# A change to a kernel

A Trainium2 kernel in raw Bass. Each change is traced through the code before it is run; then its result is given, and at the end why.

## The inputs

From the reference program:

~~~python
D_MODEL = 1024
BATCH = 1
SEQ = 1024
DEPTH = 1
DEC_BATCH = 1
DEC_SEQ = 32
PAST_LEN = 256
CHUNK = 64
QBLK = 128
H_A = 4
HD_A = 64
W_A = H_A * HD_A
H_I = 4
D_I = 32
TOPK_MAX = 256
H_B = 4
DK_B = 48
DV_B = 96
W_B = H_B * DV_B
GATE_RANK = 16
GLA_TAU = 16.0
H_C = 4
HD_C = 96
W_C = H_C * HD_C
CONV_W = 4
D_MIX = W_A + W_B + W_C
N_EXPERTS = 16
N_GROUPS = 4
EXPERTS_PER_GROUP = N_EXPERTS // N_GROUPS
TOP_K_EXPERTS = 2
D_EXPERT = 256
ALPHA = float((2 * DEPTH) ** 0.25)
BETA = float((8 * DEPTH) ** -0.25)
LN_EPS = 1e-5
_IN_SIZES = (W_A, W_A, W_A, H_I * D_I, D_I, H_I, H_B * DK_B, H_B * DK_B, W_B, W_B, GATE_RANK, W_C, W_C, W_C)
P_IN = sum(_IN_SIZES)
_IN_SPLITS = tuple(int(s) for s in np.cumsum(_IN_SIZES)[:-1])
F32 = jnp.float32
kernel_name = 'hybrid_dsa_gla_mlstm_moe_stream_step'
~~~

The reference program's inputs, by name, type and shape:

~~~text
x_prompt: float32 [1, 1024, 1024]
x_sample: float32 [1, 32, 1024]
cache_k: float32 [1, 1, 256, 4, 64]
cache_v: float32 [1, 1, 256, 4, 64]
cache_kidx: float32 [1, 1, 256, 32]
state_gla: float32 [1, 1, 4, 48, 96]
state_mlstm_C: float32 [1, 1, 4, 96, 96]
state_mlstm_n: float32 [1, 1, 4, 96]
state_mlstm_m: float32 [1, 1, 4]
state_conv: float32 [1, 1, 3, 384]
ln0_g: float32 [1024]
ln0_b: float32 [1024]
w_in: float32 [1, 1024, 3252]
w_gla_a2: float32 [1, 16, 192]
b_gla_a: float32 [1, 192]
g_gla: float32 [1, 384]
conv_w: float32 [1, 4, 384]
conv_b: float32 [1, 384]
w_mq: float32 [1, 4, 96, 96]
w_mk: float32 [1, 4, 96, 96]
w_if: float32 [1, 1152, 8]
b_if: float32 [1, 8]
g_mlstm: float32 [1, 384]
w_out: float32 [1, 1024, 1024]
ln1_g: float32 [1, 1024]
ln1_b: float32 [1, 1024]
w_router: float32 [1024, 16]
b_router: float32 [16]
w_exp_gate: float32 [1, 16, 1024, 256]
w_exp_up: float32 [1, 16, 1024, 256]
w_exp_down: float32 [1, 16, 256, 1024]
ln2_g: float32 [1, 1024]
ln2_b: float32 [1, 1024]
~~~

## The kernel

This version passes the check below. Parts that the changes do not touch are left out, as marked.

~~~python
import concourse.bass as bass
from concourse import mybir
from contextlib import ExitStack
import math
F32 = mybir.dt.float32
U32 = mybir.dt.uint32
I32 = mybir.dt.int32
ALU = mybir.AluOpType
ACT = mybir.ActivationFunctionType
AX = mybir.AxisListType
D = 1024
KD = D // 128
SEQ, SMP, PAST = 1024, 32, 256
NPT = SEQ // 128
NT = NPT + 1
CHUNK = 64
H = 4
HA, WA = 64, 256
DI = 32
TOPK_P = min(256, SEQ // 4)
TOPK_S = min(256, (PAST + SMP) // 4)
DK, DV, WB = 48, 96, 384
RANK, TAU = 16, 16.0
HC, WC, CW = 96, 384, 4
P_IN = 3 * WA + H * DI + DI + H + 2 * H * DK + 2 * WB + RANK + 3 * WC
NE, NG, EPG, FF = 16, 4, 4, 256
# ... lines 27 to 36 left out
CUTS = [0, 512, 932, 1316, 1700, 2100, 2484, 2868, P_IN]
NCUT = len(CUTS) - 1
WCUT = max(b - a for a, b in zip(CUTS, CUTS[1:]))
def tokens(t):
    return 128 if t < NPT else SMP
def keys(t):
    return 128 * (t + 1) if t < NPT else PAST + SMP
def selects(t):
    return keys(t) > (TOPK_P if t < NPT else TOPK_S)
def score_units(t):
    if not selects(t):
        return []
    return [(h, a, min(512, keys(t) - a)) for a in range(0, keys(t), 512) for h in range(H)]
def units_before(t):
    return sum(len(score_units(u)) for u in range(t))
# ... lines 52 to 59 left out
    def S(name):
        if name not in sems:
            sems[name] = nc.alloc_semaphore(name)
        return sems[name]
# ... lines 64 to 68 left out
def build(nc, a, o):
    ctx = ExitStack()
    with ctx:
# ... lines 72 to 79 left out
        before = keep("before", [128, NT, 2])
        gatew = keep("gatew", [128, NT, 2])
        ps = [ctx.enter_context(nc.psum_tensor(f"bank_pair{i}", [128, 1024], F32)) for i in range(4)]
        ones = keep("ones", [128, 128])
        chosen_sum = keep("chosen_sum", [128, NE])
        trunk(nc, a, o, ident, ones, chosen_sum, expert, before, gatew, ps, x1_d, slot_d)
        experts(nc, a, o, ident, ones, chosen_sum, expert, before, gatew, ps, x1_d, slot_d, eo_d, em_d)
SLOTS_T = 18
ORDER = [0, 1, 7, 4, 5, 2, 3, 6]
def weave(strands):
    for _ in range(SLOTS_T):
        for strand in strands:
            next(strand, None)
    for strand in strands:
# ... lines 94 to 99 stand in the diff
NWIN = 3
def prob_slot(h, v):
    return 2 * h + 1 + v
# ... lines 103 to 111 left out
def use(t, what, which):
    return 2 + sum(len(bank_uses(u)) for u in range(t)) + bank_uses(t).index((what, which))
def trunk(nc, a, o, ident, ones, chosen_sum, expert, before, gatew, ps, x1_d, slot_d):
    ctx = ExitStack()
    S = semaphores(nc, ctx)
    x0_d = nc.dram_tensor("x0_rows", [TOKENS, D], F32, kind="Internal").ap()
    with ctx:
# ... lines 119 to 121 left out
        upper_x = sb("upper_x", [128, 128])
# ... lines 123 to 134 left out
        ln1g, ln1b = sb("ln1g", [128, D]), sb("ln1b", [128, D])
        ggla, gml = sb("ggla", [128, WB]), sb("gml", [128, WC])
        a2b = sb("a2b", [RANK + 1, H * DK])
        cw, cb = sb("cw", [HC, H, CW]), sb("cb", [HC, H])
        wmq, wmk = sb("wmq", [HC, H, HC]), sb("wmk", [HC, H, HC])
        wif = sb("wif", [HC, 3 * H, 2 * H])
        bif = sb("bif", [128, 2 * H])
        wr, br = sb("wr", [128, KD, NE]), sb("br", [128, NE])
# ... lines 143 to 146 left out
        zw = sb("zw", [128, 2, H])
# ... lines 148 to 158 left out
        vc = sb("vc", [128, 2, WA])
        qT = sb("qT", [128, 2, 2, 128])
        qiT = sb("qiT", [128, 128])
        rel = sb("rel", [128, 2, 512])
        score = sb("score", [128, 2, SEQ])
# ... lines 164 to 166 left out
        cach = lm[:, 0:2 * (WA + H * DI)].rearrange("p (b w) -> p b w", b=2)
        x1 = lm
        pT = sb("pT", [128, 2, 4, 128])
        y = sb("y", [128, D])
        yT = sb("yT", [128, KD, 128])
        idx8 = sb("idx8", [128, 8], U32)
        slots_i = sb("slots_i", [128, NT, 2], I32)
        small = sb("small", [128, 288])
# ... lines 175 to 186 left out
        ccx = sb("ccx", [HC, H, CW - 1 + 128])
# ... lines 188 to 197 left out
        scv = small[0:HC, 100:100 + H * (CW - 1)].rearrange("p (h j) -> p h j", h=H)
        Z = [ps[0][:, 0:512], ps[0][:, 512:1024]]
# ... lines 200 to 206 stand in the diff
        STAT1, MV1, RSTD1, NB1 = 16, 28, 30, 31
        AMAX, ANEG, ASUM, AINV = 32, 36, 40, 44
        GMS, GRSTD = 52, 56
        GATES, LF, LNT, GI, DEN, EM, REC, MMS, MRSTD = 60, 68, 72, 76, 80, 84, 88, 92, 96
        RS, RSEL, RPAIR, RGS, RTOP, RF = 112, 128, 144, 168, 176, 184
        RIN, RSELM, RO, RSUM, RSCR = 192, 208, 224, 256, 272
        sm = lambda n, i, w=1: small[0:n, i:i + w]
        h4 = lambda bank, p, n: bank[0:p, :].rearrange("p (h n) -> p h n", h=H)[:, :, 0:n]
        zbank = lambda i: Z[i % 2]
        def tile_strands(f_attend, f_route, f_recur, f_project, f_select):
            weave([f_project(0)])
            for t in range(NT + 2):
                weave([strand(u) for strand, u in ((f_attend, t - 1), (f_route, t - 2), (f_recur, t), (f_project, t + 1),
                                                   (f_select, t)) if 0 <= u < NT])
        def nothing(t):
# ... lines 222 to 224 left out
        def _(sp):
            def load_x(t):
# ... lines 227 to 230 left out
                src = a["x_prompt"][0, 128 * t:128 * t + n] if t < NPT else a["x_sample"][0]
                sp.dma_start(x0[0:n, t % 2, :], src).then_inc(S(f"x_loaded{t % 2}"), 16)
            def project(t):
# ... lines 234 to 238 left out
                for s in range(SLOTS_T):
                    if half < 2 * NCUT:
                        i, j = 2 * NCUT * t + half, ORDER[half // 2]
                        k0, c0, c1 = KD // 2 * (half % 2), CUTS[j], CUTS[j + 1]
                        if i >= NWIN:
                            before_t, before_half = divmod(i - NWIN, 2 * NCUT)
                            if before_half % 2:
                                sp.wait_ge(S("p_ps"), use(before_t, "cut", before_half // 2) + 1)
                            else:
                                sp.wait_ge(S("half_cuts"), (i - NWIN) // 2 + 1)
                        sp.dma_start(win[:, i % NWIN, :, 0:c1 - c0],
# ... lines 250 to 255 stand in the diff
                    if s == 8:
                        sp.wait_ge(S("p_copied"), use(t, "cut", 1) + 1)
                        sp.dma_start(kout[0, 0, r0:r0 + n].rearrange("s h d -> s (h d)"), zqk[0:n, WA:2 * WA]).then_inc(S("kv_stored"), 16)
                        sp.dma_start(vout[0, 0, r0:r0 + n].rearrange("s h d -> s (h d)"), va[0:n, t, :]).then_inc(S("kv_stored"), 16)
                        sp.dma_start(iout[0, 0, r0:r0 + n], zix[0:n, H * DI:H * DI + DI]).then_inc(S("kv_stored"), 16)
                    if s == 15 and t >= NPT - 1:
                        sp.wait_ge(S("p_copied"), use(t, "cut", ORDER.index(5)) + 1)
# ... lines 263 to 266 left out
            def attend(t):
# ... lines 268 to 299 left out
        def _(pool):
            G = nc.gpsimd
            n_step = [0]
            def step(ins):
                n_step[0] += 1
                ins.then_inc(S("pool_step"), 1)
                pool.wait_ge(S("pool_step"), n_step[0])
# ... lines 307 to 332 left out
            def constants():
# ... lines 334 to 356 left out
                G.tensor_scalar(mid_s[:], upper[0:SMP, 0:SMP], half_s[:, 0:1], None, ALU.subtract).then_inc(S("consts"), 1)
# ... lines 358 to 361 left out
                pool.dma_start(cS["s"][:, :, 0:HC], a["state_mlstm_C"][0, 0].rearrange("h d e -> d h e")).then_inc(S("states_loaded"), 16)
                with nc.allow_non_contiguous_dma("a column of the state"):
                    pool.dma_start(cS["s"][:, :, HC], a["state_mlstm_n"][0, 0].rearrange("h d -> d h")).then_inc(S("states_loaded"), 16)
                    for h in range(H):
                        pool.dma_start(scv[:, h, :], a["state_conv"][0, 0][:, HC * h:HC * h + HC].rearrange("j d -> d j")).then_inc(S("states_loaded"), 16)
                pool.dma_start(slot_d.rearrange("(p n) one -> p (n one)", p=128), zeros_i).then_inc(S("slots_cleared"), 16)
            def attend(t):
                n = tokens(t)
                for s in range(SLOTS_T):
                    if s == 13:
                        if t == 0:
                            pool.wait_ge(S("vec_loaded"), 16 * N_VEC)
# ... lines 374 to 388 stand in the diff
                        for k in range(2):
                            pool.indirect_dma_start(
                                out=slot_d, out_offset=bass.IndirectOffsetOnAxis(ap=slots_i[0:n, t, k:k + 1], axis=0),
                                in_=tok_id[0:n, t:t + 1], in_offset=None).then_inc(S("ids_stored"), 16)
                            pool.wait_ge(S("ids_stored"), 16 * (2 * t + k + 1))
                    yield
            def recur(t):
                n = tokens(t)
                for s in range(SLOTS_T):
                    if s == 2:
                        if t == 0:
                            pool.wait_ge(S("vec_loaded"), 16 * N_VEC)
# ... lines 401 to 405 left out
                    if s == 13:
# ... lines 407 to 410 left out
                        G.tensor_tensor(y[0:n, WA:WA + WB], yb[0:n], eg[0:n], ALU.mult).then_inc(S("yb_ready"), 1)
# ... lines 412 to 414 left out
                    if s == 15:
                        pool.wait_ge(S("yc_normed"), t + 1)
# ... lines 417 to 426 stand in the diff
            tile_strands(attend, route, recur, project, nothing)
            pool.wait_ge(S("x1_stored"), 16 * NT)
            pool.wait_ge(S("ids_stored"), 32 * NT)
        @block.scalar
        def _(act):
            A = nc.scalar
            n_step = [0]
            def step(ins):
                n_step[0] += 1
# ... lines 436 to 459 stand in the diff
                for out, in_ in copies:
                    last = copy(out, in_)
                last.then_inc(S("p_copied"), 1)
            def ln0(t):
                xt = x0[0:tokens(t), t % 2, :]
                act.wait_ge(S("ln0_scale"), t + 1)
                A.activation(xt, xt, ACT.Identity, bias=sm(tokens(t), NB0), scale=sm(tokens(t), RSTD0)).then_inc(S("x_normed"), 1)
# ... lines 467 to 491 left out
            def project(t):
                n = tokens(t)
                kdst, kidst, r0 = (kT, kiT, 128 * t) if t < NPT else (kTs, kiTs, PAST)
                units = score_units(t)
                for s in range(SLOTS_T):
# ... lines 497 to 518 left out
                    for v in range(len(units)):
                        if SCORE_SLOT[v] == s:
                            h, k0, w = units[v]
# ... lines 522 to 529 left out
            def attend(t):
# ... lines 531 to 545 left out
                for s in range(SLOTS_T):
                    if s < 10:
                        for h, v in [(h, v) for h in range(H) for v in range(len(groups)) if prob_slot(h, v) == s]:
                            spread(h, v)
                    if s in (0, 2, 4, 6):
                        h = s // 2
# ... lines 552 to 571 stand in the diff
            def recur(t):
                n = tokens(t)
                m0t = m0[grp(t)]
# ... lines 575 to 581 stand in the diff
                    if s == 1:
                        act.wait_ge(S("vT_ps"), t + 1)
                        copy(mp[0:HC, :, 0:n], h4(RB, HC, n)).then_inc(S("vT_ready"), 1)
# ... lines 585 to 587 left out
                        act.wait_ge(S("p_copied"), use(t, "cut", NCUT - 1) + 1)
# ... lines 589 to 617 left out
                    if s == 9:
# ... lines 619 to 621 left out
                        if t == NPT:
                            act.wait_ge(S("states_loaded"), 16 * N_STATE)
# ... lines 624 to 630 left out
                        act.wait_ge(S("arg_ready"), t + 1)
                        A.activation(mw[0:n, :, 0:n], mw[0:n, :, 0:n], ACT.Exp).then_inc(S("w_ready"), 1)
                    if s == 13:
# ... lines 634 to 640 stand in the diff
            n_step = [0]
            def step(ins):
                n_step[0] += 1
                ins.then_inc(S("dve_step"), 1)
                dve.wait_ge(S("dve_step"), n_step[0])
            def tell(ins, name, value):
                ins.then_inc(S(name), 1)
                dve.wait_ge(S(name), value)
            TT, TS, STT = V.tensor_tensor, V.tensor_scalar, V.scalar_tensor_tensor
            def stats(src, n, stat, mv, out_sem):
# ... lines 651 to 653 left out
                TS(sm(n, mv + 1), sm(n, mv + 1), EPS, None, ALU.add).then_inc(S(out_sem), 1)
            def ln0(t):
                if t == 0:
                    dve.wait_ge(S("ident_ready"), 1)
                dve.wait_ge(S(f"x_loaded{t % 2}"), 16 * (t // 2 + 1))
                if t:
# ... lines 660 to 684 stand in the diff
            def select(t):
                n, K = tokens(t), keys(t)
                sc = score[0:n, t % 2, 0:K]
                if t < NPT:
                    corner = score[0:CHUNK, t % 2, K - CHUNK:K]
                rounds = (TOPK_P if t < NPT else TOPK_S) // 8 if selects(t) else 0
                for s in range(SLOTS_T):
# ... lines 692 to 697 stand in the diff
                            step(V.memset(corner, OUTSIDE if selects(t) else NEG))
                    for _ in range(rounds * sum(ROUNDS[:s + 1]) // sum(ROUNDS) - rounds * sum(ROUNDS[:s]) // sum(ROUNDS)):
                        step(V.max(top8[0:n], sc))
                        step(V.match_replace(sc, top8[0:n], sc, NEG))
                    if s == SLOTS_T - 1 and selects(t):
                        step(TS(sc, sc, NEG, NEG, ALU.not_equal, ALU.mult))
                    yield
            def attend(t):
                n, K = tokens(t), keys(t)
                ng = len(block_groups(t))
                for s in range(SLOTS_T):
                    if s in (0, 2, 4, 6):
# ... lines 710 to 720 left out
                        TS(sm(n, ANEG + h), sm(n, AMAX + h), -HA ** -0.5, None, ALU.mult).then_inc(S("lm_ready"), 1)
# ... lines 722 to 727 left out
                    if s == 13:
                        dve.wait_ge(S("x0_back"), 16 * (t + 1))
                        for c in range(2):
                            dve.wait_ge(S("wo_ps"), 2 * t + c + 1)
                            cs = slice(512 * c, 512 * c + 512)
# ... lines 733 to 744 stand in the diff
                n = tokens(t)
                sg, sel = sm(n, RS, NE), sm(n, RSEL, NE)
                g4 = lambda v: v.rearrange("p (g e) -> p g e", g=NG)
                dve.wait_ge(S("route_exp"), t + 1)
# ... lines 749 to 752 left out
                for d in (1, 2, 3):
                    ins = TT(pair[:, :, at:at + 4 - d], g4(sel)[:, :, 0:4 - d], g4(sel)[:, :, d:4], ALU.add)
# ... lines 755 to 767 left out
                for k in range(2):
                    ins = TS(sm(n, RO + NE * k, NE), iota16[0:n], expert[0:n, t, k:k + 1], None, ALU.is_equal)
                step(ins)
                tell(TT(sm(n, RSUM, NE), sm(n, RO, NE), sm(n, RO + NE, NE), ALU.add), "chosen", t + 1)
                for k in range(2):
                    ins = V.tensor_tensor_reduce(sm(n, RSCR, NE), sm(n, RO + NE * k, NE), sg, 1.0, 0.0, ALU.mult, ALU.add,
                                                 gatew[0:n, t, k:k + 1])
                    step(ins)
                step(TT(sm(n, RF + 2), gatew[0:n, t, 0:1], gatew[0:n, t, 1:2], ALU.add))
                step(V.reciprocal(sm(n, RF + 3), sm(n, RF + 2)))
                step(TS(gatew[0:n, t, :], gatew[0:n, t, :], sm(n, RF + 3), None, ALU.mult))
            def place(t):
# ... lines 780 to 786 stand in the diff
                TT(chosen_sum[0:n], chosen_sum[0:n], sm(n, RSUM, NE), ALU.add).then_inc(S("slots_ready"), 1)
            def recur(t):
                n = tokens(t)
                g = grp(t)
# ... lines 791 to 806 stand in the diff
                        STT(out=gtmp[0:n, 0, :], in0=gtmp[0:n, 1, :], scalar=2.0, in1=RA[0:n, 0:H * DK], op0=ALU.mult,
                            op1=ALU.subtract).then_inc(S("lg_in"), 1)
# ... lines 809 to 811 left out
                        for j in range(CW):
                            for h in range(H):
                                if j == 0:
                                    ins = TS(xconv[:, h, 0:n], ccx[:, h, 0:n], cw[:, h, 0:1], cb[:, h:h + 1], ALU.mult, ALU.add)
                                else:
                                    ins = STT(out=xconv[:, h, 0:n], in0=ccx[:, h, j:j + n], scalar=cw[:, h, j:j + 1],
                                              in1=xconv[:, h, 0:n], op0=ALU.mult, op1=ALU.add)
                            if j < CW - 1:
                                step(ins)
                        tell(ins, "conv_done", t + 1)
# ... lines 822 to 827 stand in the diff
                        STT(out=qk[0:n, 0], in0=zg[0:n, 0], scalar=DK ** -0.5, in1=v4(dec[0:n, 0, :]), op0=ALU.mult, op1=ALU.mult)
                        TT(qk[0:n, 1], zg[0:n, 1], v4(dec[0:n, 1, :]), ALU.mult).then_inc(S("qk_ready"), 1)
                        TT(gS2[:], gS[g][:], ecol[:, :, 0:1].to_broadcast([128, 2, DV]), ALU.mult).then_inc(S("gS2_ready"), 1)
                    if s == 6:
# ... lines 832 to 837 left out
                        TT(sm(n, LF, H), sm(n, LF, H), sm(n, LNT, H), ALU.subtract).then_inc(S("lf_ready"), 1)
# ... lines 839 to 841 left out
                    if s == 8:
# ... lines 843 to 848 left out
                        for h in range(H):
                            ins = V.tensor_tensor_scan(mm[:, h, 0:n], h4(RB, 128, n)[:, h], mi[:, h, 0:n], m0[g][:, h:h + 1], ALU.add, ALU.max)
# ... lines 851 to 861 left out
                    if s == 11:
# ... lines 863 to 865 left out
                        for h in range(H):
                            ins = STT(out=mw[0:n, h, 0:n], in0=mw[0:n, h, 0:n], scalar=sm(n, GI + h), in1=minmask[0:n, 0:n],
# ... lines 868 to 897 left out
                    if s == 15:
                        dve.wait_ge(S("ml_scale"), t + 1)
                        TT(hd(y[0:n, WA + WB:]), hd(y[0:n, WA + WB:]), wide(sm(n, MRSTD, H), HC), ALU.mult).then_inc(S("yc_normed"), 1)
# ... lines 901 to 903 left out
        def _(pe):
            E = nc.tensor
            mmul = E.matmul
            n_step = [0]
            def step(ins):
                n_step[0] += 1
                ins.then_inc(S("pe_step"), 1)
# ... lines 911 to 918 stand in the diff
                    pe.wait_ge(S("p_copied"), i - 1)
                return zbank(i)
            def project(t):
                n = tokens(t)
                units = score_units(t)
                ki = kiT if t < NPT else kiTs
                half = 0
                for s in range(SLOTS_T):
# ... lines 927 to 933 stand in the diff
                                    tr(zb[:, 128 * c:128 * c + 128], cach[:, b, 128 * c:128 * c + 128])
                                tr(zb[:, 256:384], cach[:, b, WA:]).then_inc(S("p_ps"), 1)
# ... lines 936 to 965 left out
                    for v in range(len(units)):
                        if SCORE_SLOT[v] == s:
                            h, k0, w = units[v]
# ... lines 969 to 974 left out
            def attend(t):
# ... lines 976 to 988 left out
                def turn(h, v):
# ... lines 990 to 995 left out
                    if g == gb and t:
                        pe.wait_ge(S("x1T_ready"), 2 * t)
                    for b in range(b0, b0 + nb):
                        kb = min(128, K - 128 * b)
                        last = tr(TA[0:kb, 128 * (b - b0):128 * (b - b0) + n], lm[0:n, 128 * b:128 * b + kb])
                    last.then_inc(S("pT_ps"), 1)
                def values(h, v):
                    b0, nb = groups[v]
# ... lines 1004 to 1010 stand in the diff
                        last = mmul(MA[0:n, HA * h:HA * h + HA], pT[0:kb, g % 2, b - b0, 0:n], vv[:, HA * h:HA * h + HA],
                                    start=(b == 0), stop=(128 * b + kb == K))
                    last.then_inc(S("pv_done"), 1)
                for s in range(SLOTS_T):
# ... lines 1015 to 1025 left out
                    if s == 10:
                        pe.wait_ge(S("ya_ready"), t + 1)
                        pe.wait_ge(S("yb_ready"), t + 1)
# ... lines 1029 to 1036 stand in the diff
                        if c == 0:
                            if t == 0:
                                pe.wait_ge(S("w_out_loaded"), 16)
                            pe.wait_ge(S("yT_ready"), 2 * t + 2)
                            pe.wait_ge(S("lm_ready"), H * (t + 1))
                        for k in range(KD):
# ... lines 1043 to 1069 stand in the diff
                g = grp(t)
                mid, half = (mid_p, half_p) if t < NPT else (mid_s, half_s)
                zvt, zmt = zv[0:n, t % 2, :], zm[0:n, t % 2]
                done = lambda name: pe.wait_ge(S(name), t + 1)
                for s in range(SLOTS_T):
                    if s == 0:
                        if t == 0:
                            done("consts")
                            pe.wait_ge(S("vec_loaded"), 16 * N_VEC)
                        if t == NPT:
                            pe.wait_ge(S("states_loaded"), 16 * N_STATE)
# ... lines 1081 to 1088 left out
                    if s == 1:
                        done("glrT_ready")
                        done("ccx_ready")
                        mmul(RA[0:n, 0:H * DK], glrT[:, 0:n], a2b[:], start=True, stop=True).then_inc(S("lgpre_ps"), 1)
# ... lines 1093 to 1095 left out
                    if s == 4:
                        done("lg_ready")
                        lgf = lg[0:n].rearrange("p h d -> p (h d)")
                        mmul(RA[0:n, 0:256], mid[0:n, 0:n], lgf, start=True, stop=True)
                        for p in range(2):
                            last = mmul(RA[:, 256 + 2 * p:258 + 2 * p], lgf[:, 128 * p:128 * p + 128], half[0:n, :], start=True, stop=True)
# ... lines 1102 to 1107 stand in the diff
                    if s == 5:
                        done("dec_ready")
                        for h in range(H):
                            last = mmul(RA[0:HC, 128 * h:128 * h + n], wmk[:, h, :], uT[:, h, 0:n], start=True, stop=True)
# ... lines 1112 to 1206 left out
def mlps(nc, a, ident, ones, chosen_sum, expert, before, gatew, at_i, more_i, w_at, w_more, xr, g2, b2, ps, x1_d, slot_d, eo_d, em_d):
    ctx = ExitStack()
    S = semaphores(nc, ctx)
    with ctx:
# ... lines 1211 to 1238 left out
        with nc.Block() as block:
# ... lines 1240 to 1309 left out
            def _(dve):
                V = nc.vector
# ... lines 1312 to 1318 left out
                def step(ins):
                    n_step[0] += 1
                    ins.then_inc(S("place_step"), 1)
                    dve.wait_ge(S("place_step"), n_step[0])
# ... lines 1323 to 1345 left out
            def _(pe):
                E = nc.tensor
# ... lines 1348 to 1382 left out
        with nc.Block() as block:
# ... lines 1384 to 1434 left out
            def _(dve):
                V = nc.vector
# ... lines 1437 to 1456 left out
            def _(pe):
                E = nc.tensor
# ... lines 1459 to 1485 left out
def combine(nc, o, at_i, w_at, xr, g2, b2, eo_d):
    ctx = ExitStack()
    S = semaphores(nc, ctx)
    AHEAD = 3
    LAG = 2
    with ctx:
# ... lines 1492 to 1498 left out
        def _(sp):
            for t in range(NT):
                n = tokens(t)
                sp.wait_ge(S("y_ready"), t + 1)
                dst = o["y_p"][0, 128 * t:128 * t + n] if t < NPT else o["y_s"][0]
# ... lines 1504 to 1509 left out
            def step(ins):
                n_step[0] += 1
                ins.then_inc(S("pool2_step"), 1)
                pool.wait_ge(S("pool2_step"), n_step[0])
# ... lines 1514 to 1542 left out
        def _(dve):
            V = nc.vector
            n_step = [0]
            def step(ins):
                n_step[0] += 1
                ins.then_inc(S("dve2_step"), 1)
                dve.wait_ge(S("dve2_step"), n_step[0])
# ... lines 1550 to 1576 left out
def kernel(**inputs):
# ... lines 1578 to 1581 left out
    arrays, ins, outs = {}, {}, {}
# ... lines 1583 to 1585 left out
        ins[name] = nc.dram_tensor(f"in_{name}", arr.shape, mybir.dt.from_np(arr.dtype), kind="ExternalInput").ap()
    for name, shape in OUTS:
        outs[name] = nc.dram_tensor(f"out_{name}", shape, F32, kind="ExternalOutput").ap()
# ... lines 1589 to 1591 left out
~~~

## The check

Each version is built for the chip and then run in the instruction-level simulator with its race detector on. The run must end, and the outputs must be finite and agree with the reference within bounds. A version can fail by a data race, a semaphore race, a deadlock, NaN or inf, wrong values, a read of memory that it has not written, or a refusal by the build. The simulator fills memory that was never written with NaN and refuses most reads of bytes that still belong to an earlier tile. The race detector takes semaphore waits and drains, with what follows from them, as order. Queue order serves between TensorE's matmuls and transposes, except in the row-tile case below; on another engine it does not order a compute instruction's write after an earlier compute instruction's read, whatever the distance. It also counts as data races, when nothing orders them, two engines on one PSUM bank and 32-partition quadrant, reads included; two matmuls from different row tiles of one tiling mode into one bank and quadrant; and two Pool instructions in which different Q7 cores both read or both write the same 16 partitions, the cores being counted from each operand's start partition. A wait on an engine's compute instruction covers its earlier compute instructions. Most reads of SBUF or PSUM bytes last written under another tensor's name are refused, padding included.

## Change 1, to the kernel above

~~~diff
--- before.py
+++ after.py
@@ -94,6 +94,8 @@
         assert next(strand, "over") == "over"
 CUT_SLOT = [2 * c + 2 for c in range(NCUT)]
 LN0_SLOT = 9
+CHOOSE_SLOT = 2
+PLACE_SLOT = 3
 TURN_SLOT = [6, 8]
 SCORE_SLOT = [10, 10, 12, 12, 14, 14, 16, 16]
 ROUNDS = [0, 1, 1, 2, 2, 3, 2, 3, 2, 3, 2, 2, 4, 2, 2, 1, 0, 0]
@@ -200,7 +202,20 @@
         RA, RB = ps[1][:, 0:512], ps[1][:, 512:1024]
         SC = ps[2]
         TA, MA = ps[3][:, 0:512], ps[3][:, 512:1024]
-        N_VEC = 22
+        bc = lambda v: v.partition_broadcast(128)
+        cache_loads = [(cach[:, :, 0:WA], a["cache_k"][0, 0].rearrange("(b p) h d -> p b (h d)", p=128))]
+        cache_loads += [(cach[:, :, WA + DI * h:WA + DI * h + DI], a["cache_kidx"][0, 0].rearrange("(b p) d -> p b d", p=128)) for h in range(H)]
+        vec_loads = [
+            (a2b[0:RANK, :], a["w_gla_a2"][0]), (a2b[RANK:RANK + 1, :], a["b_gla_a"]),
+            (wmq[:], a["w_mq"][0].rearrange("h d e -> d h e")), (wmk[:], a["w_mk"][0].rearrange("h d e -> d h e")),
+            (wif[:], a["w_if"][0].rearrange("(b d) g -> d b g", d=HC)), (bif[:], bc(a["b_if"][0])),
+            (ggla[:], bc(a["g_gla"][0])), (gml[:], bc(a["g_mlstm"][0])),
+            (wr[:], a["w_router"].rearrange("(k p) e -> p k e", p=128)), (br[:], bc(a["b_router"])),
+            (vc[:], a["cache_v"][0, 0].rearrange("(b p) h d -> p b (h d)", p=128)),
+            (ln1g[:], bc(a["ln1_g"][0])), (ln1b[:], bc(a["ln1_b"][0])),
+        ]
+        vec_loads += [(cw[:, h, :], a["conv_w"][0][:, HC * h:HC * h + HC].rearrange("j d -> d j")) for h in range(H)]
+        N_VEC = len(vec_loads)
         N_STATE = 1 + H + 2 + H
         grp = lambda t: "p" if t < NPT else "s"
         STAT0, MV0, RSTD0, NB0 = 0, 12, 14, 15
@@ -250,6 +265,10 @@
                                      a["w_in"][0, 128 * k0:128 * k0 + 512, c0:c1].rearrange("(k p) n -> p k n", p=128)).then_inc(
                                          S(f"win_loaded{i % NWIN}"), 16)
                         half += 1
+                    if t == 0:
+                        with nc.allow_non_contiguous_dma("small vectors"):
+                            for dst, src in vec_loads[2 * s:2 * s + 2]:
+                                sp.dma_start(dst, src).then_inc(S("vec_loaded"), 16)
                     if s == 2:
                         sp.wait_ge(S("x0_ready"), t + 1)
                         sp.dma_start(x0_d[128 * t:128 * t + n], x0[0:n, t % 2, :]).then_inc(S(f"x0_stored{t % 2}"), 16)
@@ -374,15 +393,17 @@
                         pool.wait_ge(S("ln1_stats"), t + 1)
                         norm_scale(n, MV1, RSTD1, NB1, "ln1_scale")
                         pool.wait_ge(S("x1_normed"), t + 1)
-                        step(G.tensor_tensor(x1[0:n], x1[0:n], ln1g[0:n], ALU.mult))
-                        G.tensor_tensor(x1[0:n], x1[0:n], ln1b[0:n], ALU.add).then_inc(S("x1_ready"), 1)
-                        pool.wait_ge(S("x1_ready"), t + 1)
+                        step(G.tensor_tensor(x1[0:n, 0:D // 2], x1[0:n, 0:D // 2], ln1g[0:n, 0:D // 2], ALU.mult))
+                        G.tensor_tensor(x1[0:n, 0:D // 2], x1[0:n, 0:D // 2], ln1b[0:n, 0:D // 2], ALU.add).then_inc(S("x1_left"), 1)
+                    if s == 14:
+                        pool.wait_ge(S("x1_left"), t + 1)
+                        pool.wait_ge(S("x1_right"), t + 1)
                         pool.dma_start(x1_d[128 * t:128 * t + n], x1[0:n]).then_inc(S("x1_stored"), 16)
                     yield
             def route(t):
                 n = tokens(t)
                 for s in range(SLOTS_T):
-                    if s == 1:
+                    if s == PLACE_SLOT:
                         pool.wait_ge(S("slots_ready"), t + 1)
                         if t == 0:
                             pool.wait_ge(S("slots_cleared"), 16)
@@ -417,10 +438,26 @@
                         G.tensor_tensor(y[0:n, WA + WB:], y[0:n, WA + WB:], gml[0:n], ALU.mult).then_inc(S("yc_ready"), 1)
                     yield
             def project(t):
+                n = tokens(t)
+                units = score_units(t)
                 for s in range(SLOTS_T):
                     if s == 0 and t == 0:
                         ln0(0)
                         constants()
+                    for v in range(len(units)):
+                        if SCORE_SLOT[v] == s:
+                            h, k0, w = units[v]
+                            u = units_before(t) + v
+                            pool.wait_ge(S("p_copied"), use(t, "score", v) + 1)
+                            r, sc = rel[0:n, u % 2, 0:w], score[0:n, t % 2, k0:k0 + w]
+                            if h == 0:
+                                pool.wait_ge(S("lm_ready"), H * (t - 1))
+                            ins = G.tensor_scalar(r if h else sc, r, zw[0:n, t % 2, h:h + 1], None, ALU.mult)
+                            if h:
+                                step(ins)
+                                ins = G.tensor_tensor(sc, sc, r, ALU.add)
+                            ins.then_inc(S("rel_used"), 1)
+                            pool.wait_ge(S("rel_used"), u + 1)
                     if s == LN0_SLOT and t + 1 < NT:
                         ln0(t + 1)
                     yield
@@ -436,24 +473,9 @@
                 ins.then_inc(S("act_step"), 1)
                 act.wait_ge(S("act_step"), n_step[0])
             copy = lambda out, in_: A.activation(out, in_, ACT.Copy)
-            bc = lambda v: v.partition_broadcast(128)
-            small_loads = [
-                (cach[:, :, 0:WA], a["cache_k"][0, 0].rearrange("(b p) h d -> p b (h d)", p=128)),
-                (a2b[0:RANK, :], a["w_gla_a2"][0]), (a2b[RANK:RANK + 1, :], a["b_gla_a"]),
-                (wmq[:], a["w_mq"][0].rearrange("h d e -> d h e")), (wmk[:], a["w_mk"][0].rearrange("h d e -> d h e")),
-                (wif[:], a["w_if"][0].rearrange("(b d) g -> d b g", d=HC)), (bif[:], bc(a["b_if"][0])),
-                (ggla[:], bc(a["g_gla"][0])), (gml[:], bc(a["g_mlstm"][0])),
-                (ln1g[:], bc(a["ln1_g"][0])), (ln1b[:], bc(a["ln1_b"][0])),
-                (wr[:], a["w_router"].rearrange("(k p) e -> p k e", p=128)), (br[:], bc(a["b_router"])),
-                (vc[:], a["cache_v"][0, 0].rearrange("(b p) h d -> p b (h d)", p=128)),
-            ]
-            for h in range(H):
-                small_loads.append((cw[:, h, :], a["conv_w"][0][:, HC * h:HC * h + HC].rearrange("j d -> d j")))
-                small_loads.append((cach[:, :, WA + DI * h:WA + DI * h + DI], a["cache_kidx"][0, 0].rearrange("(b p) d -> p b d", p=128)))
-            assert len(small_loads) == N_VEC
-            with nc.allow_non_contiguous_dma("small vectors"):
-                for dst, src in small_loads:
-                    act.dma_start(dst, src).then_inc(S("vec_loaded"), 16)
+            with nc.allow_non_contiguous_dma("the cache's heads"):
+                for dst, src in cache_loads:
+                    act.dma_start(dst, src).then_inc(S("cache_loaded"), 16)
                 act.dma_start(cb[:], a["conv_b"][0].rearrange("(h d) -> d h", d=HC)).then_inc(S("cb_loaded"), 16)
             def evacuate(i, copies):
                 act.wait_ge(S("p_ps"), i + 1)
@@ -552,20 +574,22 @@
                         act.wait_ge(S("lm_ready"), H * t + h + 1)
                         A.activation(lm[0:n, 0:K], lm[0:n, 0:K], ACT.Exp, bias=sm(n, ANEG + h), scale=HA ** -0.5,
                                      accum_out=sm(n, ASUM + h)).then_inc(S("probs_ready"), 1)
-                    if s in (10, 11):
-                        g = s - 10
+                    for g in (0, 1) if s == 10 else ():
                         act.wait_ge(S("yT_ps"), 2 * t + g + 1)
                         if t:
                             act.wait_ge(S("route_ps"), t)
-                        copy(yT[:, 4 * g:4 * g + 4, 0:n], h4(TA, 128, n)).then_inc(S("yT_ready"), 1)
+                        copy(yT[:, 4 * g:4 * g + 4, 0:n], h4((TA, MA)[g], 128, n)).then_inc(S("yT_ready"), 1)
                     if s == 13:
                         act.wait_ge(S("ln1_scale"), t + 1)
                         A.activation(x1[0:n], x1[0:n], ACT.Identity, bias=sm(n, NB1), scale=sm(n, RSTD1)).then_inc(S("x1_normed"), 1)
-                    if s in (16, 17):
-                        g = s - 16
+                    for g in (0, 1) if s == 17 else ():
                         act.wait_ge(S("x1T_ps"), 2 * t + g + 1)
-                        copy(yT[:, 4 * g:4 * g + 4, 0:n], h4(TA, 128, n)).then_inc(S("x1T_ready"), 1)
-                    if s == 17:
+                        copy(yT[:, 4 * g:4 * g + 4, 0:n], h4((TA, MA)[g], 128, n)).then_inc(S("x1T_ready"), 1)
+                    yield
+            def route(t):
+                n = tokens(t)
+                for s in range(SLOTS_T):
+                    if s == 0:
                         act.wait_ge(S("route_ps"), t + 1)
                         A.activation(sm(n, RS, NE), MA[0:n, 0:NE], ACT.Exp, scale=-1.0).then_inc(S("route_exp"), 1)
                     yield
@@ -575,7 +599,10 @@
                 for s in range(SLOTS_T):
                     if s == 0:
                         act.wait_ge(S("ccT_ps"), t + 1)
-                        act.wait_ge(S("carry_done"), t + 1)
+                        if t == 0:
+                            act.wait_ge(S("consts"), 1)
+                        else:
+                            act.wait_ge(S("carry_done"), t)
                         copy(ccx[:, :, CW - 1:CW - 1 + n], h4(RA, HC, n)).then_inc(S("ccx_ready"), 1)
                         act.wait_ge(S("glrT_ps"), t + 1)
                         copy(glrT[:, 0:n], RB[0:RANK + 1, 0:n]).then_inc(S("glrT_ready"), 1)
@@ -634,7 +661,7 @@
                         act.wait_ge(S("hs_ready"), t + 1)
                         A.activation(gtmp[0:n].rearrange("p a b -> p (a b)"), y[0:n, WA + WB:], ACT.Square).then_inc(S("ml_sq"), 1)
                     yield
-            tile_strands(attend, nothing, recur, project, nothing)
+            tile_strands(attend, route, recur, project, nothing)
         @block.vector
         def _(dve):
             V = nc.vector
@@ -660,25 +687,9 @@
                     dve.wait_ge(S("x_normed"), t)
                 stats(x0[0:tokens(t), t % 2, :], tokens(t), STAT0, MV0, "ln0_stats")
             def project(t):
-                n = tokens(t)
-                units = score_units(t)
                 for s in range(SLOTS_T):
                     if s == 0 and t == 0:
                         ln0(0)
-                    for v in range(len(units)):
-                        if SCORE_SLOT[v] == s:
-                            h, k0, w = units[v]
-                            u = units_before(t) + v
-                            dve.wait_ge(S("p_copied"), use(t, "score", v) + 1)
-                            wi = zw[0:n, t % 2, h:h + 1]
-                            r, sc = rel[0:n, u % 2, 0:w], score[0:n, t % 2, k0:k0 + w]
-                            if h == 0:
-                                if t >= 2:
-                                    dve.wait_ge(S("lm_ready"), H * (t - 1))
-                                ins = TS(sc, r, wi, None, ALU.mult)
-                            else:
-                                ins = STT(out=sc, in0=r, scalar=wi, in1=sc, op0=ALU.mult, op1=ALU.add)
-                            tell(ins, "rel_used", u + 1)
                     if s == LN0_SLOT - 1 and t + 1 < NT:
                         ln0(t + 1)
                     yield
@@ -692,6 +703,8 @@
                     if s == 0:
                         if t == 0:
                             dve.wait_ge(S("slots_cleared"), 16)
+                        if selects(t):
+                            dve.wait_ge(S("rel_used"), units_before(t + 1))
                         if t < NPT and not selects(t):
                             step(V.memset(sc, 0.0))
                         if t < NPT:
@@ -733,12 +746,16 @@
                             tell(STT(out=x1[0:n, cs], in0=x1[0:n, cs], scalar=ALPHA, in1=SC[0:n, cs],
                                      op0=ALU.mult, op1=ALU.add), "residual_done", 2 * t + c + 1)
                         stats(x1[0:n], n, STAT1, MV1, "ln1_stats")
+                    if s == 14:
+                        dve.wait_ge(S("x1_normed"), t + 1)
+                        step(TT(x1[0:n, D // 2:], x1[0:n, D // 2:], ln1g[0:n, D // 2:], ALU.mult))
+                        TT(x1[0:n, D // 2:], x1[0:n, D // 2:], ln1b[0:n, D // 2:], ALU.add).then_inc(S("x1_right"), 1)
                     yield
             def route(t):
                 for s in range(SLOTS_T):
-                    if s == 0:
+                    if s == CHOOSE_SLOT:
                         choose(t)
-                    if s == 1:
+                    if s == PLACE_SLOT:
                         place(t)
                     yield
             def choose(t):
@@ -780,7 +797,7 @@
                 n = tokens(t)
                 dve.wait_ge(S("pos_ps"), t + 1)
                 for k in range(2):
-                    step(V.tensor_tensor_reduce(sm(n, RSCR, NE), MA[0:n, 16:32], sm(n, RO + NE * k, NE), 1.0, 0.0,
+                    step(V.tensor_tensor_reduce(sm(n, RSCR, NE), RB[0:n, 0:NE], sm(n, RO + NE * k, NE), 1.0, 0.0,
                                                 ALU.mult, ALU.add, before[0:n, t, k:k + 1]))
                 step(STT(out=sm(n, RF + 6, 2), in0=expert[0:n, t, :], scalar=float(SLOTS), in1=before[0:n, t, :], op0=ALU.mult, op1=ALU.add))
                 step(V.tensor_copy(slots_i[0:n, t, :], sm(n, RF + 6, 2)))
@@ -791,16 +808,10 @@
                 hd = lambda v: v.rearrange("p (h d) -> p h d", h=H)
                 wide = lambda v, w: v.unsqueeze(2).to_broadcast([v.shape[0], H, w])
                 for s in range(SLOTS_T):
-                    if s == 0:
-                        if t == 0:
-                            dve.wait_ge(S("consts"), 1)
-                            dve.wait_ge(S("vec_loaded"), 16 * N_VEC)
-                            dve.wait_ge(S("cb_loaded"), 16)
-                        if t == NPT:
-                            dve.wait_ge(S("states_loaded"), 16 * N_STATE)
-                            tell(V.tensor_copy(ccx[:, :, 0:CW - 1], scv[:]), "carry_done", t + 1)
-                        else:
-                            tell(V.tensor_copy(ccx[:, :, 0:CW - 1], ccx[:, :, 128:128 + CW - 1]), "carry_done", t + 1)
+                    if s == 0 and t == 0:
+                        dve.wait_ge(S("consts"), 1)
+                        dve.wait_ge(S("vec_loaded"), 16 * N_VEC)
+                        dve.wait_ge(S("cb_loaded"), 16)
                     if s == 1:
                         dve.wait_ge(S("lgpre_ps"), t + 1)
                         step(TS(gtmp[0:n, 1, :], RA[0:n, 0:H * DK], 0.0, None, ALU.min))
@@ -822,6 +833,10 @@
                     if s == 2:
                         dve.wait_ge(S("gla_ln"), t + 1)
                         TT(lg[0:n, :, 0:DK], hd(gtmp[0:n, 1, :]), hd(gtmp[0:n, 0, :]), ALU.subtract).then_inc(S("lg_ready"), 1)
+                        if t + 1 == NPT:
+                            dve.wait_ge(S("states_loaded"), 16 * N_STATE)
+                        if t + 1 < NT:
+                            V.tensor_copy(ccx[:, :, 0:CW - 1], scv[:] if t + 1 == NPT else ccx[:, :, 128:128 + CW - 1]).then_inc(S("carry_done"), 1)
                     if s == 5:
                         dve.wait_ge(S("dec_ready"), t + 1)
                         v4 = lambda v: v.rearrange("p (h d) -> p h d", h=H)
@@ -911,8 +926,9 @@
                 pe.wait_ge(S("pe_step"), n_step[0])
             tr = lambda out, in_: E.transpose(out, in_, ident[0:in_.shape[0], 0:in_.shape[0]])
             def four(src, n, g):
+                bank = (TA, MA)[g]
                 for k in range(4):
-                    last = tr(TA[:, 128 * k:128 * k + n], src[:, 512 * g + 128 * k:512 * g + 128 * k + 128])
+                    last = tr(bank[:, 128 * k:128 * k + n], src[:, 512 * g + 128 * k:512 * g + 128 * k + 128])
                 return last
             def bank(i):
                 if i >= 2:
@@ -927,7 +943,7 @@
                     if s == 0:
                         if t == 0:
                             pe.wait_ge(S("ident_ready"), 1)
-                            pe.wait_ge(S("vec_loaded"), 16 * N_VEC)
+                            pe.wait_ge(S("cache_loaded"), 16 * len(cache_loads))
                             for b in range(2):
                                 zb = bank(b)
                                 for c in range(2):
@@ -1004,7 +1020,7 @@
                     g = gb + len(groups) * h + v
                     pe.wait_ge(S("pT_ready"), g + 1)
                     if g == gb and t:
-                        pe.wait_ge(S("slots_ready"), t)
+                        pe.wait_ge(S("route_exp"), t)
                     for b in range(b0, b0 + nb):
                         kb = min(128, K - 128 * b)
                         vv = va[0:kb, b, :] if t < NPT else (vc[0:kb, b, :] if b < 2 else va[0:kb, t, :])
@@ -1029,8 +1045,6 @@
                         pe.wait_ge(S("yc_ready"), t + 1)
                         pe.wait_ge(S("pT_ready"), groups_before(t + 1))
                         four(y[0:n], n, 0).then_inc(S("yT_ps"), 1)
-                    if s == 11:
-                        pe.wait_ge(S("yT_ready"), 2 * t + 1)
                         four(y[0:n], n, 1).then_inc(S("yT_ps"), 1)
                     if s in (12, 13):
                         c = s - 12
@@ -1043,27 +1057,28 @@
                             last = mmul(SC[0:n, 512 * c:512 * c + 512], yT[:, k, 0:n], w_out[:, k, 512 * c:512 * c + 512],
                                         start=(k == 0), stop=(k == KD - 1))
                         last.then_inc(S("wo_ps"), 1)
-                    if s in (16, 17):
-                        g = s - 16
-                        if g == 0:
-                            pe.wait_ge(S("x1_ready"), t + 1)
-                            pe.wait_ge(S("wo_ps"), 2 * t + 2)
-                        else:
-                            pe.wait_ge(S("x1T_ready"), 2 * t + 1)
-                        four(x1[0:n], n, g).then_inc(S("x1T_ps"), 1)
                     if s == 17:
+                        pe.wait_ge(S("wo_ps"), 2 * t + 2)
+                        for g in range(2):
+                            pe.wait_ge(S(("x1_left", "x1_right")[g]), t + 1)
+                            four(x1[0:n], n, g).then_inc(S("x1T_ps"), 1)
+                    yield
+            def route(t):
+                n = tokens(t)
+                for s in range(SLOTS_T):
+                    if s == 0:
                         pe.wait_ge(S("x1T_ready"), 2 * t + 2)
                         for k in range(KD):
                             last = mmul(MA[0:n, 0:NE], yT[:, k, 0:n], wr[:, k, :], start=(k == 0), stop=(k == KD - 1))
                         last.then_inc(S("route_ps"), 1)
-                    yield
-            def route(t):
-                n = tokens(t)
-                for s in range(SLOTS_T):
-                    if s == 1:
+                    if s == PLACE_SLOT:
                         pe.wait_ge(S("chosen"), t + 1)
-                        mmul(MA[0:n, 16:32], ones[:, 0:n], chosen_sum[:], start=True, stop=False)
-                        mmul(MA[0:n, 16:32], upper_x[0:n, 0:n], sm(n, RSUM, NE), start=False, stop=True).then_inc(S("pos_ps"), 1)
+                        if t + 2 < NT:
+                            pe.wait_ge(S("vT_ready"), t + 3)
+                        else:
+                            pe.wait_ge(S("mlstm_state"), NT)
+                        mmul(RB[0:n, 0:NE], ones[:, 0:n], chosen_sum[:], start=True, stop=False)
+                        mmul(RB[0:n, 0:NE], upper_x[0:n, 0:n], sm(n, RSUM, NE), start=False, stop=True).then_inc(S("pos_ps"), 1)
                     yield
             def recur(t):
                 n = tokens(t)
@@ -1102,6 +1117,8 @@
                         last.then_inc(S("cum_ps"), 1)
                         done("u_ready")
                         done("vT_ready")
+                        if t >= 2:
+                            pe.wait_ge(S("slots_ready"), t - 1)
                         for h in range(H):
                             last = mmul(RB[0:HC, 128 * h:128 * h + n], wmq[:, h, :], uT[:, h, 0:n], start=True, stop=True)
                         last.then_inc(S("qc_ps"), 1)
~~~

### Trace

1. The hunks, in order.
 - Constants `CHOOSE_SLOT = 2`, `PLACE_SLOT = 3`.
 - `vec_loads` and `cache_loads` move up into `trunk`; `N_VEC` becomes a length.
 - SP issues two `vec_loads` per slot when t is 0.
 - Pool normalizes only the left half of x1 (`x1_left`) and stores at slot 14; its route moves to slot 3.
 - Pool takes the score sums (`rel`, `score`, `zw`, `rel_used`).
 - ACT loads only the cache and `cb`, copies both yT halves at slot 10 and both x1T halves at slot 17, from TA and MA, and gets a `route` strand with the exp at slot 0.
 - ACT waits `consts` or `carry_done` t.
 - DVE loses the scores, waits `rel_used` in `select`, does the right half (`x1_right`), reads positions from RB, and makes the carry at recur slot 2.
 - PE: `four` picks TA or MA; `cache_loaded`; values wait `route_exp`; router at route slot 0; positions go to RB behind `vT_ready` or `mlstm_state`; qc waits `slots_ready`.

2. Loads. `vec_loads` has 13 + 4 = 17 entries, so `vec_loads[2*s:2*s+2]` ends at slot 8 with one. Every printed waiter asks for 16*17 = 272, the full total, so no partial count is trusted. `cache_loads` has 1 + 4 = 5, and PE waits for 80. Destinations are defined above the list. Could SP block before slot 8? It waits on cut progress, `x0_ready` and `p_copied` of project(0). The printed PE part of project(0) needs the cache and ident; vectors are first awaited in recur(0), after project(0) has been woven alone. PE still executes `pe.wait_ge(S("vec_loaded"), 16 * N_VEC)` there, which covers vc, wr and a2b later. DVE's same wait covers ln1g, ln1b and br. Pool has its own at recur slot 2 and attend slot 13.

3. Scores on Pool. Units exist from t=2 (384 keys against 256). For t=2: four units at slots 10, 10, 12, 12; for t=7: eight; for t=8: 288 keys, four. All operands are SBUF: `rel`, `score`, and a [n,1] scalar of `zw`, so the Pool rule against PSUM is kept. Head 0 writes `sc` and increments; heads 1 to 3 scale `r` under `step`, then add. Each ends on `pool.wait_ge(S("rel_used"), u + 1)`, so the next read of `sc` is ordered even across Pool instructions, which the Trainium skill's GPSIMD page says do not order one another across cores.

4. Is score[t%2] free? Tile t-2 last used it in DVE's attend; its four heads bring `lm_ready` to 4(t-1), exactly Pool's wait: 4 at t=2, 28 at t=8. In the other direction, `select(t)` waits `units_before(t+1)` before its corner memset: 4 at t=2, 8 at t=3. For t=0 and 1 DVE itself fills the buffer. ACT's wait before refilling `rel` is left out; the count it can use still goes up once per unit and has one incrementer. The writer of `zw` is left out too.

5. Does a blocking Pool make a cycle? Pool slot 10 waits an ACT copy of slot 10. That needs PE slot 10, whose `yb_ready` and `yc_ready` for attend(t) were made in the previous trip, since recur(t) runs one trip before attend(t). Pool recur prints slots 2, 13, and 15, with a few lines hidden under 2 and 13. Pool slot 13 waits `ln1_stats`, which DVE gives at slot 13 after wo_ps. DVE does not wait on `rel_used` for that trip's sums within that trip. No printed cycle.

6. x1 halves. DVE at slot 14 waits `x1_normed`, multiplies columns 512 up under `step`, adds, increments `x1_right`. Pool works on columns 0 to 511. The bytes are disjoint, and both follow ACT's pass. The store waits both semaphores. PE transposes g=0 after `x1_left` and g=1 after `x1_right`, matching the columns `512 * g`. Pool slot 14 needs DVE slot 14, which needs ACT slot 13: no cycle. The old `x1_ready` has no printed waiter left.

7. MA as second transpose bank. Is the attention output still being read when `four(y, 1)` writes MA? PE waits `ya_ready` t+1 at slot 10; the line that raises it is left out, but y's first columns come from MA and PE reads that y here, so the read of MA is behind it. ACT's copy raises `yT_ready` 2t+2, which PE awaits at slot 12, before x1T reuses TA and MA at slot 17. The router, next trip slot 0, waits `x1T_ready` 2t+2 before writing MA. Values of attend(t) wait `route_exp` t, covering ACT's read for tile t-1. `prob_slot(0,0)` is 1, so ACT's first pT copy follows slot 0 and values cannot precede the router's slot. For t=1 in trip 2: route(0) raises `route_exp` to 1 at ACT slot 0, as awaited.

8. yT and RS. ACT overwrites yT at slot 10 after `route_ps` t, and at slot 17 after x1T_ps, which follows PE's `wo_ps` 2t+2. Could ACT write RS while DVE's `choose` of the previous tile still reads `sg`, which happens after `chosen`? Middle trips: PE recur waits `slots_ready` t-1 at slot 4, after that read, and the next `route_ps` follows. Last: for route(8), trip 9 has no recur, but ACT's attend(8) waits `lm_ready` of heads at slots 4 and 6, incremented after DVE's choose(7) at slot 2. Ordered.

9. Positions in RB. Route(u) runs with recur(u+2). PE slot 3 waits `vT_ready` u+3, the copy of that very recur: 3 for u=0, 9 for u=6. The next printed RB write, qc at slot 4, waits `slots_ready` t-1: 1 at t=2, 7 at t=8, exactly place(t-2), whose read precedes that increment. Since the PSUM page counts two engines on one bank and quadrant as a collision, this matters, and both sides are ordered. For u=7 and 8 PE waits `mlstm_state` 9; where that is incremented and whether it follows recur(8)'s last RB reader is left out. Between u=7 and u=8, `chosen` 9 comes after DVE's place(7). `start=True` on `ones` restarts the bank; no printed open group is in RB then.

10. The router chain inside a trip: ACT slot 0, DVE slot 2, PE slot 3, DVE and Pool slot 3, PE slot 4. It runs forward only.

11. Carry. At recur(t) slot 2 DVE has finished conv (`tell(ins, "conv_done", t + 1)`) and copies columns 128 to 130 to 0 to 2. Increments give count t before recur(t): ACT waits 1 at t=1, 8 at t=8. At t=7 the source is `scv`, after `states_loaded`. The next conv reads columns 0 to 2 behind ACT's `ccx_ready`; DVE's wait for it lies in left-out lines, needed already for ACT's own columns. Tile 0: the old copy read columns 128 to 130, so constants must have zeroed those; now columns 0 to 2 must be zero directly. The clearing line in `constants` is left out. A whole-tensor clear suits both, a tail-only clear would read unwritten bytes.

12. Weighing. No printed line yields a fault. Open are the extent of the ccx clear, which would mean a read of unwritten memory, and the reach of `mlstm_state`, which would mean a race or hang. The riskiest new access is the position matmul in RB, closed for tiles through 6 by `pe.wait_ge(S("vT_ready"), t + 3)` and by `pe.wait_ge(S("slots_ready"), t - 1)`. The forecast is a pass.

Verdict before the run: it passes the check (chance of passing: 79 in 100).

### Result

The version passed the check.

## Why change 1 passed

A near version was refused by the build:

~~~text
ValueError: I-592: Engine Pool is invalid for TensorScalarPtr instruction. Must be DVE. A scalar_tensor_tensor runs only on the Vector engine (DVE), and the compiler refuses the program. Use nc.vector.scalar_tensor_tensor
  line 460, in _: tile_strands(attend, route, recur, project, nothing)
  line 232, in tile_strands: weave([strand(u) for strand, u in ((f_attend, t - 1), (f_route, t - 2), (f_recur, t), (f_project, t + 1),
  line 92, in weave: next(strand, None)
  line 454, in project: ins = G.scalar_tensor_tensor(out=sc, in0=r, scalar=wi, in1=sc, op0=ALU.mult, op1=ALU.add)
~~~

From that version to this one (the hunks that bear on the fault; 9 others are left out):

~~~diff
--- before.py
+++ after.py
@@ -446,11 +450,11 @@
                             u = units_before(t) + v
                             pool.wait_ge(S("p_copied"), use(t, "score", v) + 1)
-                            wi = zw[0:n, t % 2, h:h + 1]
                             r, sc = rel[0:n, u % 2, 0:w], score[0:n, t % 2, k0:k0 + w]
                             if h == 0:
                                 pool.wait_ge(S("lm_ready"), H * (t - 1))
-                                ins = G.tensor_scalar(sc, r, wi, None, ALU.mult)
-                            else:
-                                ins = G.scalar_tensor_tensor(out=sc, in0=r, scalar=wi, in1=sc, op0=ALU.mult, op1=ALU.add)
+                            ins = G.tensor_scalar(r if h else sc, r, zw[0:n, t % 2, h:h + 1], None, ALU.mult)
+                            if h:
+                                step(ins)
+                                ins = G.tensor_tensor(sc, sc, r, ALU.add)
                             ins.then_inc(S("rel_used"), 1)
                             pool.wait_ge(S("rel_used"), u + 1)
~~~

The score sums are the easiest place to break: they moved from DVE to Pool, and DVE had used `STT(out=sc, in0=r, scalar=wi, in1=sc, op0=ALU.mult, op1=ALU.add)`. The near version kept that instruction as `G.scalar_tensor_tensor(...)`, and the build refused it at that line: the message says a scalar_tensor_tensor runs only on DVE. That rule comes from the message.

This version splits the operation. `ins = G.tensor_scalar(r if h else sc, r, zw[0:n, t % 2, h:h + 1], None, ALU.mult)` scales, and for heads 1 to 3 `ins = G.tensor_tensor(sc, sc, r, ALU.add)` adds. The passing kernel already ran a Pool `tensor_scalar` with a column scalar: `half_s[:, 0:1]` in `constants`.

The split writes `r` in place, so the add needs `step(ins)`, which waits on `pool_step` before reading `r`. `rel_used` is raised only by the last instruction, so its count still covers both the use of `rel` and the update of `score`; `select` then waits `units_before(t + 1)`. Dropping `step(ins)` would leave the add unordered after the scale (not run). The other differing hunks do not touch the refused instruction.

On a chip. No chip run of this version is shown, and a pass in the simulator leaves that open.

The trace in hindsight. The forecast was right. Step 3 came nearest to the deciding place: it followed the split, the `step` and the final `rel_used` wait. It tested the operands only against PSUM, and did not ask whether Pool takes each instruction, which is what the near version failed on. Step 12 ranked the RB matmul as riskiest and left this out.

The counts hold: 17 vector loads, 272, 80, `lm_ready` 4 and 28, `rel_used` 4 and 8, `vT_ready` 3 and 9, `slots_ready` 1 and 7.

Steps 7, 9 and 11 leaned on left-out lines: the raiser of `ya_ready`, the place of `mlstm_state`, and the extent of the ccx clear. The pass settles them for the simulator.

To carry over. When a fused DVE instruction is moved to Pool, check that Pool takes that instruction at all (a scalar_tensor_tensor it does not). If it is split in two, check the wait between the halves and that the completion semaphore sits on the second.
